# A change to a kernel

A Trainium2 kernel in raw Bass. Each change is traced through the code before it is run; then its result is given, and at the end why.

## The inputs

From the reference program:

~~~python
D_MODEL = 1024
BATCH = 1
SEQ = 512
DEPTH = 1
DEC_BATCH = 8
DEC_SEQ = 8
PAST_LEN = 1024
PAGE_SIZE = 128
H_NSA = 8
DK = 64
G_KV = 2
HPG = H_NSA // G_KV
KV_SLOTS = 4
CMP_STRIDE = 16
CMP_BLOCK = 2 * CMP_STRIDE
SLC_BLOCK = 64
N_SELECT = 16
WINDOW = 512
Q_BLOCK = 128
H_GLA = 4
DK_GLA = 64
DV_GLA = 128
GATE_RANK = 16
GATE_TAU = 16.0
GLA_CHUNK = 64
N_BUCKETS = 32
MAX_DISTANCE = 128
PEER_HEADS = 8
N_KEYS = 128
N_EXPERTS = N_KEYS * N_KEYS
PEER_QDIM = 256
PEER_TOPK = 16
PEER_BLOCK = 128
EPS = 1e-6
NEG = -1e30
FORCE = 1e4
IN_SIZES = (H_NSA * DK,) + (G_KV * DK,) * 6 + (3 * H_NSA, H_GLA * DK_GLA, H_GLA * DK_GLA, H_GLA * DV_GLA, GATE_RANK, H_GLA * DV_GLA)
D_IN = sum(IN_SIZES)
D_MIX = H_NSA * DK + H_GLA * DV_GLA
kernel_name = 'hybrid_nsa_gla_peer_step'
~~~

The reference program's inputs, by name, type and shape:

~~~text
x_prompt: float32 [1, 512, 1024]
x_sample: float32 [8, 8, 1024]
cache_kv: float32 [80, 128, 4, 2, 64]
cache_win: float32 [8, 512, 2, 2, 64]
state_gla: float32 [8, 4, 64, 128]
page_table: int32 [8, 8]
norm1_g: float32 [1024]
w_in: float32 [1024, 2856]
qn_g: float32 [64]
kn_cmp_g: float32 [64]
kn_slc_g: float32 [64]
kn_win_g: float32 [64]
cmp_w_pos: float32 [2, 2, 32]
cmp_proj: float32 [2, 2, 64, 64]
rel_bias: float32 [32, 8]
nsa_gate_b: float32 [24]
nsa_out_g: float32 [512]
gla_a_up: float32 [16, 256]
gla_a_b: float32 [256]
gla_out_g: float32 [128]
w_out: float32 [1024, 1024]
norm2_g: float32 [1024]
peer_wq: float32 [1024, 2048]
peer_qn_g: float32 [256]
peer_k1: float32 [8, 128, 128]
peer_k2: float32 [8, 128, 128]
peer_u: float32 [16384, 1024]
peer_v: float32 [16384, 1024]
~~~

## The kernel

This version passes the check below. Parts that the changes do not touch are left out, as marked.

~~~python
from contextlib import ExitStack
import numpy as np
import concourse.bass as bass
from concourse import mybir
ALU = mybir.AluOpType
ACT = mybir.ActivationFunctionType
F32 = mybir.dt.float32
F32R = mybir.dt.float32r
BF16 = mybir.dt.bfloat16
I32 = mybir.dt.int32
U32 = mybir.dt.uint32
X = mybir.AxisListType.X
P = 128
D = 1024
KD = D // P
SEQ = 512
DEC_B, DEC_T = 8, 8
NT = SEQ // P + 1
TOK = NT * P
NTOK = SEQ + DEC_B * DEC_T
PAST, PAGE = 1024, 128
NPAGE = PAST // PAGE
H, DK, G, HPG = 8, 64, 2, 4
STRIDE = 16
NSUB = PAGE // STRIDE
WIN = 512
HG, DKG, DVG, RANK = 4, 64, 128, 16
TAU = 16.0
NB, MAXD = 32, 128
PH, NKEY, PQ, TOPK = 8, 128, 256, 16
# ... lines 31 to 33 left out
SIZES = dict(q=H * DK, kc=G * DK, vc=G * DK, ks=G * DK, vs=G * DK, kw=G * DK, vw=G * DK, gate=3 * H,
             qg=HG * DKG, kg=HG * DKG, vg=HG * DVG, al=RANK, rg=HG * DVG)
# ... lines 36 to 41 left out
DMAX = PAST + DEC_T - 1
LVEC = DMAX + P + 1
class Shared:
    pass
def part(S, name, lo=0, hi=NT):
# ... lines 47 to 49 left out
def sb(nc, ctx, name, shape, dt=F32):
    return ctx.enter_context(nc.sbuf_tensor(name, shape, dt))
def load_start(nc, S):
# ... lines 53 to 55 left out
    with nc.Block() as block:
        @block.sync
        def _(sp):
# ... lines 59 to 61 left out
            sp.dma_start(S.ident[:], S.c_ident[:, :]).then_inc(s_in, 16)
# ... lines 63 to 71 left out
def norm_transposed(nc, S, tag, x, xn, gain, out_T):
    with ExitStack() as ctx:
        stat = sb(nc, ctx, f"{tag}_stat", [P, 2, NT])
        gcol = sb(nc, ctx, f"{tag}_gcol", [P, KD])
        s_g = nc.alloc_semaphore(f"{tag}_gain_loaded")
# ... lines 77 to 81 left out
        s_ev = nc.alloc_semaphore(f"{tag}_chunk_moved")
        with nc.Block() as block:
            @block.sync
            def _(sp):
                with nc.allow_non_contiguous_dma(reason="1024 gains, one per partition and chunk"):
                    sp.dma_start(gcol[:], gain.rearrange("(k p) -> p k", p=P)).then_inc(s_g, 16)
            @block.scalar
            def _(act):
# ... lines 90 to 95 left out
                act.wait_ge(s_g, 16)
                for k in range(KD):
                    act.wait_ge(s_tr, k + 1)
                    act.activation(out_T[:, k, :], S.ps2[:, k % 4, 0:TOK], ACT.Copy,
                                   scale=gcol[:, k:k + 1]).then_inc(s_ev, 1)
# ... lines 101 to 110 left out
            def _(pe):
                pe.wait_ge(s_xn, NT)
                for k in range(KD):
                    if k >= 4:
                        pe.wait_ge(s_ev, k - 3)
                    for t in range(NT):
                        last = pe.transpose(S.ps2[:, k % 4, t * P:(t + 1) * P], xn[:, t, k * P:(k + 1) * P], S.ident[:])
                    last.then_inc(s_tr, 1)
def project_in(nc, S):
    with ExitStack() as ctx:
# ... lines 121 to 131 left out
        with nc.Block() as block:
            @block.tensor
            def _(pe):
                pe.wait_ge(s_w, 16 * KD)
                with pe.Fori(0, PCH) as c:
                    for t in range(NT):
                        pe.wait_ge(s_free, c * NT + t + 1)
                        for k in range(KD):
                            mm = pe.matmul(S.ps[:, t, 0:PCW], hT[:, k, t * P:(t + 1) * P],
                                           w[:, k, bass.ds(c * PCW, PCW)], start=(k == 0), stop=(k == KD - 1))
                        mm.then_inc(s_mm, 1)
            @block.vector
            def _(dve):
                dve.sem_inc(s_free, NT)
                with dve.Fori(0, PCH) as c:
                    for t in range(NT):
                        dve.wait_ge(s_mm, c * NT + t + 1)
                        dve.tensor_copy(S.pj[:, t, bass.ds(c * PCW, PCW)], S.ps[:, t, 0:PCW]).then_inc(s_free, 1)
def head_norms(nc, S):
    with ExitStack() as ctx:
        sq = sb(nc, ctx, "qk_sq", [P, NT, 12, DK])
        ms = sb(nc, ctx, "qk_ms", [P, NT, 12])
        rs = sb(nc, ctx, "qk_rs", [P, NT, 12])
        gb = sb(nc, ctx, "gate_b", [P, 3 * H])
        s_gb = nc.alloc_semaphore("gate_bias_loaded")
# ... lines 157 to 169 stand in the diff
                sp.dma_start(S.kv_prompt[0].rearrange("(t p) a g d -> p t (a g d)", p=P), kv(0, 4)).then_inc(s_out, 16)
                sp.dma_start(S.kv_sample.rearrange("b t a g d -> (b t) (a g d)"), kv(4, 5)[0:64, 0, :]).then_inc(s_out, 16)
                sp.dma_start(S.win_prompt[0].rearrange("(t p) a g d -> p t (a g d)", p=P), wv(0, 4)).then_inc(s_out, 16)
                sp.dma_start(S.win_sample[:, 0:WIN - DEC_T].rearrange("b t a g d -> b (t a g d)"),
                             S.cache_win[:, DEC_T:WIN].rearrange("b t a g d -> b (t a g d)")).then_inc(s_out, 16)
# ... lines 175 to 181 stand in the diff
                    v = src.rearrange("p t (h d) -> p t h d", d=DK)
                    dve.tensor_tensor(sq[:, :, lo:hi, :], v, v, ALU.mult)
                dve.drain()
                dve.tensor_reduce(ms[:], sq[:], X, ALU.add)
                dve.drain()
# ... lines 187 to 190 left out
                dve.tensor_tensor(S.gates[:], part(S, "gate"),
                                  gb[:].unsqueeze(1).to_broadcast([P, NT, 3 * H]), ALU.add).then_inc(s_zg, 1)
                dve.wait_ge(s_rs, 1)
                for lo, hi, src in ((0, 8, q), (8, 10, ks), (10, 12, kw)):
                    v = src.rearrange("p t (h d) -> p t h d", d=DK)
                    dve.tensor_tensor(sq[:, :, lo:hi, :], v,
                                      rs[:, :, lo:hi].unsqueeze(3).to_broadcast([P, NT, hi - lo, DK]), ALU.mult)
# ... lines 198 to 202 left out
                for i, lo, dst in ((1, 8, ks), (2, 10, kw)):
                    dve.tensor_tensor(dst.rearrange("p t (h d) -> p t h d", d=DK), sq[:, :, lo:lo + 2, :],
                                      S.gains[:, i:i + 1, :].unsqueeze(1).to_broadcast([P, NT, 2, DK]), ALU.mult)
                dve.drain().then_inc(s_fin, 1)
            @block.scalar
            def _(act):
# ... lines 209 to 226 stand in the diff
        s_rv = nc.alloc_semaphore("bias_vec_stored")
        s_t = nc.alloc_semaphore("bias_tiles_loaded")
        s_tr = nc.alloc_semaphore("qk_block_transposed")
        s_ea = nc.alloc_semaphore("qk_even_block_moved")
        s_ed = nc.alloc_semaphore("qk_odd_block_moved")
        s_gl = nc.alloc_semaphore("sample_gates_loaded")
        s_gs = nc.alloc_semaphore("sample_gates_stored")
        s_fl = nc.alloc_semaphore("bias_rows_flipped")
        s_fe = nc.alloc_semaphore("bias_rows_moved")
        scuts = [(a, min(a + 512, PAST + DEC_T)) for a in range(0, PAST + DEC_T, 512)]
        NFLIP = H + len(scuts)
        cuts = [(a, min(a + 512, LVEC)) for a in range(0, LVEC, 512)]
        sources = [S.qp[:, :, j * P:(j + 1) * P] for j in range(4)] + [part(S, "ks"), part(S, "kw")]
        targets = [S.qT[:, j, :] for j in range(4)] + [S.ksT[:], S.kwT[:]]
# ... lines 241 to 258 stand in the diff
                sp.dma_start(flipped[:], bass.AP(S.rv_t, DMAX - 384 - (P - 1), [[1, P], [LVEC, H], [1, 512]])).then_inc(s_t, 16)
                for bb in range(2):
                    for h in range(H):
                        lo = bb * 64 + h * DEC_T
                        sp.dma_start(sflip[lo:lo + DEC_T, :],
                                     bass.AP(S.rv_t, h * LVEC + DMAX - PAST - (DEC_T - 1),
# ... lines 265 to 277 stand in the diff
                dve.wait_ge(s_mm, 1)
                for i, (a, b) in enumerate(cuts):
                    dve.tensor_copy(vec[:, a:b], S.ps[0:H, 5 + i, 0:b - a])
                dve.drain().then_inc(s_vec, 1)
                dve.tensor_tensor(S.w16[:].rearrange("p a b n -> p (a b) n"),
                                  wpos[:].rearrange("p a b -> p (a b)").unsqueeze(2).to_broadcast([P, 8, NSUB]),
                                  msub[:].unsqueeze(1).to_broadcast([P, 8, NSUB]), ALU.mult)
                for i in (1, 3, 5):
                    dve.wait_ge(s_tr, i + 1)
                    dve.tensor_copy(targets[i], S.ps2[:, i % 2, 0:TOK]).then_inc(s_ed, 1)
                for i in range(NFLIP):
                    dve.wait_ge(s_fl, i + 1)
                    dst = S.toep[:, i, :] if i < H else S.sbias[:, scuts[i - H][0]:scuts[i - H][1]]
                    dve.tensor_copy(dst, S.ps[:, i % 2, 0:dst.shape[-1]]).then_inc(s_fe, 1)
            @block.scalar
            def _(act):
                for i in (0, 2, 4):
                    act.wait_ge(s_tr, i + 1)
                    act.activation(targets[i], S.ps2[:, i % 2, 0:TOK], ACT.Copy).then_inc(s_ea, 1)
            @block.tensor
            def _(pe):
                pe.wait_ge(s_neg, 1)
                pe.wait_ge(s_c, 16 * (7 + NSUB))
                for i, (a, b) in enumerate(cuts):
                    mm = pe.matmul(S.ps[0:H, 5 + i, 0:b - a], relb[:], onehot[:, a:b], start=True, stop=True)
                mm.then_inc(s_mm, 1)
                for i, src in enumerate(sources):
                    if i >= 2:
                        pe.wait_ge(s_ed if i % 2 else s_ea, i // 2)
                    for t in range(NT):
                        tr = pe.transpose(S.ps2[:, i % 2, t * P:(t + 1) * P], src[:, t, :], S.ident[:])
                    tr.then_inc(s_tr, 1)
                pe.wait_ge(s_t, 16 * (1 + 2 * H))
                pe.wait_ge(s_ea, 3)
                pe.wait_ge(s_ed, 3)
                for i in range(NFLIP):
                    if i >= 2:
                        pe.wait_ge(s_fe, i - 1)
                    src = flipped[:, i, :] if i < H else sflip[:, scuts[i - H][0]:scuts[i - H][1]]
                    pe.matmul(S.ps[:, i % 2, 0:src.shape[-1]], flips[:, 0 if i < H else 1, :], src,
                              start=True, stop=True).then_inc(s_fl, 1)
def prompt_compress(nc, S):
    N, T = 31, 4
    with ExitStack() as ctx:
# ... lines 322 to 331 left out
        with nc.Block() as block:
            @block.tensor
            def _(pe):
# ... lines 335 to 348 left out
                pe.transpose(S.ps[:, 3, 0:N], kc[:].rearrange("p g e -> p (g e)"), S.ident[0:N, 0:N]).then_inc(s_pe, 1)
# ... lines 350 to 376 left out
def prompt_attention(nc, S):
# ... lines 378 to 380 left out
    with ExitStack() as ctx:
# ... lines 382 to 386 left out
        s_q = nc.alloc_semaphore("pa_query_ready")
# ... lines 388 to 397 left out
        with nc.Block() as block:
            @block.tensor
            def _(pe):
# ... lines 401 to 407 left out
                def turn(j, u):
# ... lines 409 to 412 left out
                    for k0 in range(0, width(u), P):
                        n = min(P, width(u) - k0)
                        tr = pe.transpose(S.ps[0:n, 2 + u % 2, k0:k0 + P], p[:, u % 2, k0:k0 + n], S.ident[:])
                    tr.then_inc(s_tr, 1)
# ... lines 417 to 431 left out
                with pe.Fori(0, HPG) as j:
                    pe.wait_ge(s_q, j + 1)
# ... lines 434 to 441 left out
            def _(dve):
                def logits(j, u):
                    t, g, kind = units[u]
                    w = width(u)
                    if kind == "cmp":
                        lo = 415 - P * t
# ... lines 448 to 475 left out
                with dve.Fori(0, HPG) as j:
                    dve.tensor_copy(q[:], S.qT[:, bass.ds(j, 1), 0:SEQ].rearrange("p a n -> p (a n)")).then_inc(s_q, 1)
# ... lines 478 to 484 left out
            def _(act):
                with act.Fori(0, HPG) as j:
                    for k in range(NU + 1):
# ... lines 488 to 494 left out
                        if k >= 1:
# ... lines 496 to 501 left out
                            act.activation(pT[0:n, u % 2, 0:w], S.ps[0:n, 2 + u % 2, 0:w], ACT.Copy).then_inc(s_pt, 1)
def settle(pe, S):
    pe.transpose(S.ps[:, 2, 384:512], S.ident[:], S.ident[:])
def sample_attention(nc, S):
    NC, K1, KW = 63, PAST + DEC_T, WIN + DEC_T
    NSLC = 17
    with ExitStack() as ctx:
# ... lines 509 to 513 left out
        kT = sb(nc, ctx, "sa_kT", [P, 2, K1])
# ... lines 515 to 547 left out
        with nc.Block() as block:
            @block.sync
            def _(sp):
                sp.dma_start(pt[:], S.page_table.rearrange("b n -> (b n)").unsqueeze(0)).then_inc(m["pages_loaded"], 16)
                sp.wait_ge(m["pages_loaded"], 16)
                with sp.Fori(0, 2) as rr:
                    for par in range(2):
                        s_ld = m["even_loaded"] if par == 0 else m["odd_loaded"]
                        sp.wait_ge(m["round_read"], rr * 2 + par + 1)
                        for bb in range(2):
                            b = rr * 4 + par * 2 + bb
                            for n in range(NPAGE):
                                page = sp.value_load(pt[0:1, bass.ds(b * NPAGE + n, 1)], min_val=0,
                                                     max_val=S.cache_kv.shape[0] - 1)
                                sp.dma_start(kv[:, par, bb, n, :],
                                             S.cache_kv[bass.ds(page, 1)].rearrange("a p s g d -> p (a s g d)")).then_inc(s_ld, 16)
                            sp.dma_start(wn[:, par, bb, :, :],
                                         S.cache_win[bass.ds(b, 1)].rearrange("a (n p) s g d -> p (a n) (s g d)", p=P)).then_inc(s_ld, 16)
                            sp.dma_start(vn[:, par, bb, 0, :],
                                         S.kv_sample[bass.ds(b, 1), :, 3].rearrange("a t g d -> t (a g d)")).then_inc(s_ld, 16)
                            sp.dma_start(vn[:, par, bb, 1, :],
                                         S.win_sample[bass.ds(b, 1), WIN - DEC_T:WIN, 1].rearrange("a t g d -> t (a g d)")).then_inc(s_ld, 16)
            @block.tensor
            def _(pe):
                with pe.Fori(0, 2) as rr:
                    for par in range(2):
# ... lines 574 to 583 left out
                        for f in range(6):
# ... lines 585 to 587 left out
                            for i in range(4):
                                src = (kv[:, par, bb, part3 * 4 + i, 2 * P:3 * P] if part3 < 2 else wn[:, par, bb, i, 0:P])
                                tr = pe.transpose(S.ps[:, 4 + f % 2, i * P:(i + 1) * P], src, S.ident[:])
                            tr.then_inc(m["bank_transposed"], 1)
# ... lines 592 to 602 left out
                        for bb in range(2):
                            tr = pe.transpose(S.ps[:, 4, bb * P:bb * P + NC], kc[:, bb].rearrange("p g e -> p (g e)"),
                                              S.ident[0:NC, 0:NC])
                        tr.then_inc(m["kc_transposed"], 1)
# ... lines 607 to 621 left out
                        pe.matmul(S.ps[:, 6, 0:NC], S.grp[:], lc[:], start=True, stop=True).then_inc(m["group_summed"], 1)
                        pe.transpose(S.ps[0:NC, 4, 256:384], lc[:], S.ident[:]).then_inc(m["cmp_turned"], 1)
                        pe.wait_ge(m["exp_ready"], r1)
                        for f in range(4):
# ... lines 626 to 630 left out
                            if f < 3:
                                for i in range(4):
                                    src = ls[:, (4 * f + i) * P:(4 * f + i + 1) * P] if f < 2 else lw[:, i * P:(i + 1) * P]
                                    tr = pe.transpose(bank[:, i * P:(i + 1) * P], src, S.ident[:])
                            else:
                                pe.transpose(bank[0:DEC_T, 0:P], ls[:, PAST:K1], S.ident[:])
                                tr = pe.transpose(bank[0:DEC_T, P:2 * P], lw[:, WIN:KW], S.ident[:])
                            tr.then_inc(m["turn_bank"], 1)
# ... lines 639 to 656 left out
            def _(dve):
                dve.sem_inc(m["round_read"], 2)
                dve.memset(pext[:], 0.0)
                with dve.Fori(0, 2) as rr:
                    for par in range(2):
# ... lines 662 to 735 left out
                        for f in (1, 3):
                            dve.wait_ge(m["turn_bank"], (rr * 2 + par) * 4 + f + 1)
                            dve.wait_ge(m["turn_moved"], (rr * 2 + par) * 4 + f)
                            if f == 1:
                                dve.tensor_copy(kT[:, 0, 512:PAST], S.ps[:, 5, :]).then_inc(m["turn_moved"], 1)
                            else:
                                dve.tensor_copy(pTn[:].rearrange("p a n -> p (a n)"), S.ps[0:DEC_T, 5, 0:256]).then_inc(m["turn_moved"], 1)
# ... lines 743 to 754 left out
            def _(act):
                with act.Fori(0, 2) as rr:
                    for par in range(2):
                        r1 = rr * 2 + par + 1
                        for f in range(6):
# ... lines 760 to 762 left out
                            act.activation(dst, S.ps[:, 4 + f % 2, :], ACT.Copy).then_inc(m["bank_moved"], 1)
# ... lines 764 to 770 left out
                        for f in (0, 2):
                            act.wait_ge(m["turn_bank"], (rr * 2 + par) * 4 + f + 1)
                            if f == 0:
                                act.activation(kT[:, 0, 0:512], S.ps[:, 4, :], ACT.Copy).then_inc(m["turn_moved"], 1)
                            else:
                                act.wait_ge(m["turn_moved"], (rr * 2 + par) * 4 + f)
                                act.activation(wT[:, 0, 0:WIN], S.ps[:, 4, :], ACT.Copy).then_inc(m["turn_moved"], 1)
# ... lines 778 to 791 left out
def gla_inputs(nc, S):
    with ExitStack() as ctx:
# ... lines 794 to 806 left out
        with nc.Block() as block:
# ... lines 808 to 818 left out
            def _(pe):
                for t in range(NT):
                    tr = pe.transpose(S.ps2[0:RANK, 0, t * P:(t + 1) * P],
                                      S.pj[:, t, COL["al"]:COL["al"] + RANK], S.ident[:])
                tr.then_inc(s_tr, 1)
                for i, (_, c) in enumerate(blocks):
                    if i >= 1:
                        pe.wait_ge(s_mv, i + 1)
                    for t in range(NT):
                        tr = pe.transpose(S.ps2[:, 1, t * P:(t + 1) * P], S.pj[:, t, c:c + P], S.ident[:])
                    tr.then_inc(s_tr, 1)
# ... lines 830 to 835 left out
            def _(dve):
                dve.wait_ge(s_tr, 1)
                dve.tensor_copy(alT[:], S.ps2[0:RANK, 0, 0:TOK]).then_inc(s_mv, 1)
                for i, (dst, _) in enumerate(blocks):
                    dve.wait_ge(s_tr, i + 2)
                    dve.tensor_copy(dst, S.ps2[:, 1, 0:TOK]).then_inc(s_mv, 1)
# ... lines 842 to 860 left out
def gla_chunks(nc, S):
    GRP, NG, CLAMP, QS = 8, P // 8, 40.0, DKG ** -0.5
    with ExitStack() as ctx:
# ... lines 864 to 889 left out
        s_out = nc.alloc_semaphore("gc_states_stored")
# ... lines 891 to 952 left out
        with nc.Block() as block:
            @block.vector
            def _(dve):
# ... lines 956 to 984 left out
                for a in range(2):
                    g2 = S.gs[:, a].rearrange("p b v -> p (b v)")
                    dve.tensor_tensor(g2, g2, S.ps2[:, a, :] if a == 0 else S.ps2[:, 3, :], ALU.add)
# ... lines 988 to 994 left out
            def _(pe):
# ... lines 996 to 1010 left out
                for h in range(HG):
                    a, r = h // 2, slice(64 * (h % 2), 64 * (h % 2) + 64)
                    pe.matmul(S.ps[:, h, 2 * P:3 * P], at[:, h, :], S.pj[:, CH, V + h * DVG:V + (h + 1) * DVG], start=True, stop=False)
                    for b in range(DEC_B):
                        mm = pe.matmul(S.ps[:, h, 2 * P:3 * P], qb[r, a, b, :], S.gs[r, a, b, :], start=False, stop=(b == DEC_B - 1))
                mm.then_inc(s_o, 1)
                for a in range(2):
                    pe.wait_ge(s_vb, a + 1)
                    out = S.ps2[:, 0, :] if a == 0 else S.ps2[:, 3, :]
# ... lines 1020 to 1024 left out
            @block.sync
            def _(sp):
                sp.wait_ge(s_sv, CH)
                sp.dma_start(S.gla_prompt[0].rearrange("(a h) k v -> (h k) a v", a=2), st[:]).then_inc(s_out, 16)
                sp.wait_ge(s_new, 1)
# ... lines 1030 to 1035 stand in the diff
        gain = sb(nc, ctx, "gf_gain", [P, DVG])
        st = sb(nc, ctx, "gf_st", [P, 2, NT, HG])
        s_ld = nc.alloc_semaphore("gf_loaded")
        s_inv = nc.alloc_semaphore("gf_inverse_ready")
        s_rt = nc.alloc_semaphore("gf_root_ready")
# ... lines 1041 to 1068 left out
def mix_out(nc, S):
    with ExitStack() as ctx:
        w = sb(nc, ctx, "w_out_sb", [P, KD, D])
        mixT = sb(nc, ctx, "mixT", [P, KD, TOK])
        gcol = sb(nc, ctx, "mo_gain", [P, KD])
        st = sb(nc, ctx, "mo_st", [P, 2, NT])
        junk = sb(nc, ctx, "mo_junk", [P, H * DK])
        s_w = nc.alloc_semaphore("mo_loaded")
        s_g = nc.alloc_semaphore("mo_gains_loaded")
# ... lines 1078 to 1083 left out
        s_ev = nc.alloc_semaphore("mo_chunk_moved")
        s_mm = nc.alloc_semaphore("mo_bank_ready")
        s_free = nc.alloc_semaphore("mo_bank_free")
        with nc.Block() as block:
            @block.sync
            def _(sp):
                with nc.allow_non_contiguous_dma(reason="512 gains, one per partition and chunk"):
                    sp.dma_start(gcol[:, 0:4], S.nsa_out_g.rearrange("(k p) -> p k", p=P)).then_inc(s_g, 16)
# ... lines 1092 to 1097 left out
            def _(act):
# ... lines 1099 to 1104 left out
                act.wait_ge(s_g, 16)
                for k in range(KD):
                    act.wait_ge(s_tr, k + 1)
                    act.activation(mixT[:, k, :], S.ps2[:, k % 4, 0:TOK], ACT.Copy,
                                   scale=gcol[:, k:k + 1] if k < 4 else 1.0).then_inc(s_ev, 1)
            @block.vector
            def _(dve):
# ... lines 1112 to 1122 left out
                with dve.Fori(0, 2) as c:
                    for t in range(NT):
                        dve.wait_ge(s_mm, c * NT + t + 1)
                        x = S.x1[:, t, bass.ds(c * 512, 512)]
                        dve.tensor_tensor(x, S.ps[:, t, :], x, ALU.add).then_inc(s_free, 1)
            @block.tensor
            def _(pe):
                pe.wait_ge(s_xn, 1)
                for k in range(KD):
                    if k >= 4:
                        pe.wait_ge(s_ev, k - 3)
                    for t in range(NT):
                        tr = pe.transpose(S.ps2[:, k % 4, t * P:(t + 1) * P], S.mix[:, t, k * P:(k + 1) * P], S.ident[:])
                    tr.then_inc(s_tr, 1)
                pe.wait_ge(s_ev, KD)
                pe.wait_ge(s_w, 16 * (KD + 2))
                with pe.Fori(0, 2) as c:
                    for t in range(NT):
                        pe.wait_ge(s_free, c * NT + t + 1)
                        for k in range(KD):
                            mm = pe.matmul(S.ps[:, t, :], mixT[:, k, t * P:(t + 1) * P], w[:, k, bass.ds(c * 512, 512)],
                                           start=(k == 0), stop=(k == KD - 1))
                        mm.then_inc(s_mm, 1)
ROWS = [P] * (NT - 1) + [DEC_B * DEC_T]
GONE = -3e38
def peer_select(nc, S):
    HALF = PQ // 2
    with ExitStack() as ctx:
        wq = sb(nc, ctx, "ps_wq", [P, 2, KD, PQ])
        kk = sb(nc, ctx, "ps_keys", [P, 2, 2, HALF])
        kT = sb(nc, ctx, "ps_keysT", [P, 2, NKEY])
        gcol = sb(nc, ctx, "ps_gain", [P, 2])
        qg = sb(nc, ctx, "ps_qg", [P, 2, NTOK])
        sq = sb(nc, ctx, "ps_sq", [P, 2, NTOK])
# ... lines 1157 to 1166 left out
        cab = sb(nc, ctx, "ps_cab", [P, 2, NT, TOPK], U32)
        caf = sb(nc, ctx, "ps_caf", [P, 2, NT, TOPK])
        hot = sb(nc, ctx, "ps_hot", [P, NT * TOPK, TOPK])
        s_g = nc.alloc_semaphore("ps_gain_loaded")
        s_ld = [nc.alloc_semaphore("ps_even_head_loaded"), nc.alloc_semaphore("ps_odd_head_loaded")]
        s_q = nc.alloc_semaphore("ps_query_summed")
        s_qg = nc.alloc_semaphore("ps_query_scaled")
        s_sq = nc.alloc_semaphore("ps_squares_ready")
        s_kt = nc.alloc_semaphore("ps_keys_transposed")
        s_ke = nc.alloc_semaphore("ps_keys_moved")
        s_ss = nc.alloc_semaphore("ps_squares_summed")
        s_iv = nc.alloc_semaphore("ps_inverse_ready")
        s_rt = nc.alloc_semaphore("ps_root_ready")
        s_sc = nc.alloc_semaphore("ps_scores_summed")
        s_sv = nc.alloc_semaphore("ps_scores_moved")
        score = S.ps[:, 4:7, :].rearrange("p a (b n) -> p (a b) n", b=2)
        with nc.Block() as block:
            @block.sync
            def _(sp):
                with nc.allow_non_contiguous_dma(reason="256 gains, one per partition and half"):
                    sp.dma_start(gcol[:], S.peer_qn_g.rearrange("(a p) -> p a", p=P)).then_inc(s_g, 16)
                with sp.Fori(0, PH // 2) as i:
                    for par in range(2):
                        h = i * 2 + par
                        sp.wait_ge(s_sv, h + 1)
                        sp.dma_start(wq[:, par], S.peer_wq[:, bass.ds(h * PQ, PQ)].rearrange("(k p) n -> p k n", p=P)).then_inc(s_ld[par], 16)
                        sp.dma_start(kk[:, par, 0], S.peer_k1[bass.ds(h, 1)].rearrange("a k d -> (a k) d")).then_inc(s_ld[par], 16)
                        sp.dma_start(kk[:, par, 1], S.peer_k2[bass.ds(h, 1)].rearrange("a k d -> (a k) d")).then_inc(s_ld[par], 16)
            @block.tensor
            def _(pe):
                with pe.Fori(0, PH // 2) as i:
                    for par in range(2):
                        n = i * 2 + par + 1
                        pe.wait_ge(s_ld[par], (i + 1) * 48)
                        for a in range(2):
                            for lo, hi in ((0, SEQ), (SEQ, NTOK)):
                                for k in range(KD):
                                    mm = pe.matmul(S.ps2[:, a, lo:hi], wq[:, par, k, a * HALF:(a + 1) * HALF],
                                                   S.h2T[:, k, lo:hi], start=(k == 0), stop=(k == KD - 1))
                        mm.then_inc(s_q, 1)
                        pe.wait_ge(s_sv, n + 1)
# ... lines 1208 to 1220 stand in the diff
                                mm = pe.matmul(score[0:m, t, a * NKEY:(a + 1) * NKEY], qg[:, a, t * P:t * P + m], kT[:, a],
                                               start=True, stop=True)
# ... lines 1223 to 1231 stand in the diff
            def _(dve):
                for buf in (rs, sc, sc2, val, idf, cand, cand2, best):
                    dve.memset(buf[:], 0.0)
                dve.memset(idx[:], 0)
# ... lines 1236 to 1250 stand in the diff
                    dve.drain()
                    dve.reciprocal(rs[:, 0, 0:NT - 1], rs[:, 0, 0:NT - 1])
                    dve.reciprocal(rs[0:ROWS[-1], 0, NT - 1:NT], rs[0:ROWS[-1], 0, NT - 1:NT])
                    dve.drain().then_inc(s_iv, 1)
                def head(h, more):
# ... lines 1256 to 1274 left out
                    dve.tensor_copy(S.best[:, :, bass.ds(h, 1), :].rearrange("p t h k -> p t (h k)"), best[:])
# ... lines 1276 to 1278 left out
                    for a in range(2):
# ... lines 1280 to 1285 left out
                        dve.tensor_reduce(S.sel[:, a, :, bass.ds(h, 1), :].rearrange("p t h k -> p t (h k)"), h4, X, ALU.add)
# ... lines 1287 to 1305 left out
def peer_gates(nc, S):
    with ExitStack() as ctx:
# ... lines 1308 to 1312 left out
        s_ev = nc.alloc_semaphore("pg_block_moved")
        b3 = S.best[:].rearrange("p t h k -> p (t h) k")
        srcs = [S.sel[:, 0], S.sel[:, 1], S.best[:]]
        with nc.Block() as block:
            @block.vector
            def _(dve):
# ... lines 1319 to 1325 left out
                for i in range(3):
                    dve.wait_ge(s_tr, i + 1)
                    dve.tensor_copy(S.selT[:, i, :], S.ps2[:, i, 0:NTOK]).then_inc(s_ev, 1)
# ... lines 1329 to 1333 left out
            def _(pe):
                pe.wait_ge(s_gt, 1)
                for i, src in enumerate(srcs):
                    for t in range(NT):
                        tr = pe.transpose(S.ps2[:, i, t * P:(t + 1) * P], src[:, t].rearrange("p h k -> p (h k)"), S.ident[:])
                    tr.then_inc(s_tr, 1)
NBLK = 64
BLOCKS = NTOK // NBLK
def peer_gate_matrix(nc, S):
    STEP = 8
    ITS = NBLK // (2 * STEP)
    with ExitStack() as ctx:
# ... lines 1346 to 1351 left out
        s_ev = nc.alloc_semaphore("gm_bank_moved")
        s_st = [nc.alloc_semaphore(f"gm_block{i}_stored") for i in range(3)]
        with nc.Block() as block:
            @block.vector
            def _(dve):
                dve.sem_inc(s_mm, 4)
                with dve.Fori(0, NTOK // (2 * STEP)) as i:
                    for par in range(2):
# ... lines 1360 to 1363 left out
                        for j in range(STEP):
                            n = m * STEP + j
                            dve.tensor_scalar(o2[:, par, j], S.iota[:], S.selT[:, 1, bass.ds(n, 1)],
                                              S.selT[:, 2, bass.ds(n, 1)], ALU.is_equal, ALU.mult).then_inc(s_o2, 1)
# ... lines 1368 to 1381 left out
            def _(act):
                act.sem_inc(s_ev, 4)
                with act.Fori(0, BLOCKS // 3) as b:
                    for part in range(3):
                        act.wait_ge(s_st[part], b * 16 + 16)
                        with act.Fori(0, ITS) as i:
                            for q in range(4):
                                act.wait_ge(s_mm, (b * 3 + part) * 4 * ITS + i * 4 + q + 5)
                                act.activation(gt[:, part, :, bass.ds(i * 2 * STEP + q * 4, 4)],
                                               S.ps[:, q, :].rearrange("p (j n) -> p n j", j=4), ACT.Copy).then_inc(s_ev, 1)
# ... lines 1392 to 1402 left out
def peer_experts(nc, S):
    GS = 2
    NG = NKEY // GS
    HALF = NTOK // 2
    PASSES = [(0, 0), (0, 1), (1, 0)]
    with ExitStack() as ctx:
# ... lines 1409 to 1433 left out
        s_out = nc.alloc_semaphore("y_stored")
# ... lines 1435 to 1440 left out
        with nc.Block() as block:
            @block.sync
            def _(sp):
                def load(gr, par):
                    sp.dma_start(u[:, par], u_v[:, bass.ds(gr * GS, GS), :]).then_inc(s_u[par], 16)
                    sp.dma_start(g[:, par].rearrange("p b s n -> p b (s n)"),
                                 S.gm_dram[:, :, bass.ds(gr * GS, GS), :].rearrange("b p s n -> p b (s n)")).then_inc(s_u[par], 16)
                    sp.dma_start(v[:, par], v_v[:, bass.ds(gr * GS, GS), :]).then_inc(s_v[par], 16)
# ... lines 1449 to 1459 left out
                sp.dma_start(S.y_prompt[0].rearrange("(t p) d -> p t d", p=P), S.x1[:, 0:NT - 1, :]).then_inc(s_out, 16)
                sp.dma_start(S.y_sample.rearrange("b t d -> (b t) d"), S.x1[0:64, NT - 1, :]).then_inc(s_out, 16)
                sp.wait_ge(s_out, 32)
            @block.tensor
            def _(pe):
                def turn(n, par, s):
                    pe.wait_ge(s_ul, n * 2 + 1)
                    for k in range(KD):
                        tr = pe.transpose(S.ps[:, k // 4, (k % 4) * P:(k % 4 + 1) * P], u[:, par, s, k * P:(k + 1) * P], S.ident[:])
                        if k % 4 == 3:
                            tr.then_inc(s_tr, 1)
# ... lines 1471 to 1517 left out
            def _(act):
                def high(n, slot):
                    for half in range(2):
                        act.wait_ge(s_tr, n * 2 + half + 1)
                        act.activation(uT[:, slot, 0, half * 4:half * 4 + 4, :].rearrange("p k n -> p (k n)"),
                                       S.ps[:, half, :], ACT.Copy).then_inc(s_uh, 1)
                def group(gr, par, fills, free, last=False):
                    for s in range(GS):
# ... lines 1526 to 1537 left out
                        act.activation(vs[:, par, 0, s, :], v[:, par, s, :], ACT.Copy).then_inc(s_vh, 1)
                act.sem_inc(s_ge, 1)
                act.activation(hs[:, 0], S.h2T[:, :, 0:NTOK], ACT.Copy).then_inc(s_hh, 1)
# ... lines 1541 to 1556 left out
            def _(dve):
# ... lines 1558 to 1591 left out
                dve.tensor_tensor(hs[:, 1], S.h2T[:, :, 0:NTOK], hs[:, 0].bitcast(F32), ALU.subtract).then_inc(s_hl, 1)
# ... lines 1593 to 1599 left out
def constants():
# ... lines 1601 to 1612 left out
    misc = np.zeros((P, 40), np.float32)
# ... lines 1614 to 1621 left out
    flips = np.stack([np.eye(P)[::-1], np.kron(np.eye(P // 8), np.eye(8)[::-1])]).astype(np.float32)
# ... lines 1623 to 1636 left out
SCRATCH = [("rv", (H, LVEC)), ("gate", (DEC_B * DEC_T, 3 * H)), ("gm", (BLOCKS, P, NKEY, NBLK)), ("osa", (DEC_B, DEC_T, H, DK))]
def program(nc, S):
    with ExitStack() as ctx:
        S.ident = sb(nc, ctx, "ident", [P, P])
        S.ones = sb(nc, ctx, "ones", [P, 1])
        S.gains = sb(nc, ctx, "gains", [P, 4, DK])
        S.gates = sb(nc, ctx, "gates", [P, NT, 3 * H])
        S.ps = ctx.enter_context(nc.psum_tensor("ps", [P, 8, 512], F32))
        S.ps2 = S.ps[:].rearrange("p (a b) n -> p a (b n)", b=2)
        S.iota = sb(nc, ctx, "iota", [P, NKEY])
        S.mix = sb(nc, ctx, "mix", [P, NT, D])
        S.onsa, S.ogla = S.mix[:, :, 0:H * DK], S.mix[:, :, H * DK:D]
        S.x = S.mix
        with ExitStack() as c0:
            token_mixers(nc, S, c0)
        S.x1 = sb(nc, ctx, "x1", [P, NT, D])
        mix_out(nc, S)
        S.h2T = sb(nc, ctx, "h2T", [P, KD, TOK])
        norm_transposed(nc, S, "norm2", S.x1, S.mix, S.norm2_g, S.h2T)
        with ExitStack() as c0:
            S.selT = sb(nc, c0, "selT", [P, 3, NTOK])
# ... lines 1658 to 1665 left out
def token_mixers(nc, S, ctx):
    S.pj = sb(nc, ctx, "pj", [P, NT, D_IN])
    load_start(nc, S)
    project_in(nc, S)
    with ExitStack() as c2:
        S.qT = sb(nc, c2, "qT", [P, 4, TOK])
        S.ksT = sb(nc, c2, "ksT", [P, TOK])
        S.kwT = sb(nc, c2, "kwT", [P, TOK])
        S.cproj = sb(nc, c2, "cproj", [P, 2, DK])
        S.grp = sb(nc, c2, "grp", [P, P])
        S.misc = sb(nc, c2, "misc", [P, 40])
        S.w16 = sb(nc, c2, "w16", [P, 4, 2, NSUB])
        S.sbias = sb(nc, c2, "sbias", [P, PAST + DEC_T])
        S.grow = sb(nc, c2, "grow", [P, 4, 3])
        with ExitStack() as c3:
            S.toep = sb(nc, c3, "toep", [P, H, 512])
            S.vc = sb(nc, c3, "vc", [32, P])
# ... lines 1683 to 1688 stand in the diff
            prompt_attention(nc, S)
        sample_attention(nc, S)
    with ExitStack() as c2:
        S.gq = sb(nc, c2, "gq", [P, 2, TOK])
        S.gk = sb(nc, c2, "gk", [P, 2, TOK])
        S.gb = sb(nc, c2, "gb", [P, 2, TOK])
        S.gs = sb(nc, c2, "gs", [P, 2, DEC_B, DVG])
        S.gmask = sb(nc, c2, "gmask", [P, 2, P])
        S.seqof = sb(nc, c2, "seqof", [P, DEC_B])
# ... lines 1698 to 1700 left out
def kernel(**inputs):
# ... lines 1702 to 1709 left out
    S = Shared()
    (S.x_prompt, S.x_sample, S.cache_kv, S.cache_win, S.state_gla, S.page_table, S.norm1_g, S.w_in, S.qn_g,
     S.kn_cmp_g, S.kn_slc_g, S.kn_win_g, S.cmp_w_pos, S.cmp_proj, S.rel_bias, S.nsa_gate_b, S.nsa_out_g,
     S.gla_a_up, S.gla_a_b, S.gla_out_g, S.w_out, S.norm2_g, S.peer_wq, S.peer_qn_g, S.peer_k1, S.peer_k2,
     S.peer_u, S.peer_v) = (dram[n] for n in INPUTS)
    (S.c_reset, S.c_gmask, S.c_seqof, S.c_flips, S.c_ident, S.c_bucket, S.c_sub, S.c_group, S.c_misc, S.c_iota) = (dram[n] for n in CONSTANTS)
    (S.y_prompt, S.y_sample, S.kv_prompt, S.kv_sample, S.win_prompt, S.win_sample, S.gla_prompt, S.gla_sample) = (nc.dram_tensor("out_" + n, shape, F32, kind="ExternalOutput").ap() for n, shape in OUTPUTS)
    (S.rv_t, S.gate_t, S.gm_t, S.osa_t) = (nc.dram_tensor(n, shape, F32, kind="Internal") for n, shape in SCRATCH)
    S.rv_dram = S.rv_t.ap()
    S.gate_dram = S.gate_t.ap()
    S.gm_dram = S.gm_t.ap()
    S.osa_dram = S.osa_t.ap()
# ... lines 1722 to 1724 left out
~~~

## The check

Each version is built for the chip and then run in the instruction-level simulator with its race detector on. The run must end, and the outputs must be finite and agree with the reference within bounds. A version can fail by a data race, a semaphore race, a deadlock, NaN or inf, wrong values, a read of memory that it has not written, or a refusal by the build. The simulator fills memory that was never written with NaN and refuses most reads of bytes that still belong to an earlier tile.

## Change 1, to the kernel above

~~~diff
--- before.py
+++ after.py
@@ -157,13 +157,14 @@
         s_inv = nc.alloc_semaphore("qk_inverse_ready")
         s_rs = nc.alloc_semaphore("qk_rstd_ready")
         s_zg = nc.alloc_semaphore("gate_logits_ready")
-        s_out = nc.alloc_semaphore("kv_out_written")
+        s_out = S.s_kv_out = nc.alloc_semaphore("kv_out_written")
         s_fin = nc.alloc_semaphore("qk_normed")
         q, ks, kw = part(S, "q"), part(S, "ks"), part(S, "kw")
         with nc.Block() as block:
             @block.sync
             def _(sp):
                 sp.dma_start(gb[:], S.nsa_gate_b.partition_broadcast(P)).then_inc(s_gb, 16)
+                setup_loads(nc, S, sp)
                 sp.wait_ge(s_fin, 1)
                 kv = lambda lo, hi: S.pj[:, lo:hi, COL["kc"]:COL["kc"] + 512]
                 wv = lambda lo, hi: S.pj[:, lo:hi, COL["kw"]:COL["kw"] + 256]
@@ -175,7 +176,6 @@
                 for b in range(DEC_B):
                     sp.dma_start(S.win_sample[b, WIN - DEC_T:WIN].rearrange("t a g d -> t (a g d)"),
                                  wv(4, 5)[b * DEC_T:(b + 1) * DEC_T, 0, :]).then_inc(s_out, 16)
-                sp.wait_ge(s_out, 16 * (4 + DEC_B))
             @block.vector
             def _(dve):
                 for lo, hi, src in ((0, 8, q), (8, 10, ks), (10, 12, kw)):
@@ -209,18 +209,35 @@
                 act.wait_ge(s_inv, 1)
                 act.activation(rs[:], ms[:], ACT.Sqrt).then_inc(s_rs, 1)
                 act.wait_ge(s_zg, 1)
+                act.activation(S.gate_hj[:].rearrange("p (h j) -> p j h", j=3),
+                               S.gates[:, NT - 1, :].rearrange("p (j h) -> p j h", j=3), ACT.Sigmoid)
+                act.drain()
                 act.activation(S.gates[:], S.gates[:], ACT.Sigmoid)
+def setup_buffers(nc, S, ctx):
+    S.relb = sb(nc, ctx, "relb", [NB + 1, H])
+    S.onehot = sb(nc, ctx, "bucket_onehot", [NB + 1, LVEC])
+    S.wpos = sb(nc, ctx, "wpos", [P, 4, 2])
+    S.msub = sb(nc, ctx, "msub", [P, NSUB])
+    S.flips = sb(nc, ctx, "flips", [P, 2, P])
+    S.s_bias_in = nc.alloc_semaphore("bias_inputs_loaded")
+def setup_loads(nc, S, sp):
+    sp.dma_start(S.relb[0:NB, :], S.rel_bias[:, :]).then_inc(S.s_bias_in, 16)
+    sp.dma_start(S.onehot[:], S.c_bucket[:, :]).then_inc(S.s_bias_in, 16)
+    sp.dma_start(S.msub[:], S.c_sub[:, :]).then_inc(S.s_bias_in, 16)
+    sp.dma_start(S.cproj[:, :, :], S.cmp_proj.rearrange("k g d e -> (g d) k e")).then_inc(S.s_bias_in, 16)
+    sp.dma_start(S.grp[:], S.c_group[:, :]).then_inc(S.s_bias_in, 16)
+    sp.dma_start(S.misc[:], S.c_misc[:, :]).then_inc(S.s_bias_in, 16)
+    sp.dma_start(S.flips[:], S.c_flips.rearrange("a p n -> p a n")).then_inc(S.s_bias_in, 16)
+    with nc.allow_non_contiguous_dma(reason="position weights, one per partition"):
+        for r in range(NSUB):
+            sp.dma_start(S.wpos[r * STRIDE:(r + 1) * STRIDE, :, :],
+                         S.cmp_w_pos.rearrange("k g (h j) -> j (k g) h", j=STRIDE)).then_inc(S.s_bias_in, 16)
 def attention_setup(nc, S):
     with ExitStack() as ctx:
-        relb = sb(nc, ctx, "relb", [NB + 1, H])
-        onehot = sb(nc, ctx, "bucket_onehot", [NB + 1, LVEC])
         vec = sb(nc, ctx, "bias_vec", [H, LVEC])
-        wpos = sb(nc, ctx, "wpos", [P, 4, 2])
-        msub = sb(nc, ctx, "msub", [P, NSUB])
         flipped = sb(nc, ctx, "toep_flipped", [P, H, 512])
         sflip = sb(nc, ctx, "sbias_flipped", [P, PAST + DEC_T])
-        flips = sb(nc, ctx, "flips", [P, 2, P])
-        s_c = nc.alloc_semaphore("bias_inputs_loaded")
+        relb, onehot, wpos, msub, flips, s_c = S.relb, S.onehot, S.wpos, S.msub, S.flips, S.s_bias_in
         s_neg = nc.alloc_semaphore("mask_row_set")
         s_mm = nc.alloc_semaphore("bias_vec_summed")
         s_vec = nc.alloc_semaphore("bias_vec_ready")
@@ -241,18 +258,7 @@
         with nc.Block() as block:
             @block.sync
             def _(sp):
-                sp.dma_start(relb[0:NB, :], S.rel_bias[:, :]).then_inc(s_c, 16)
-                sp.dma_start(onehot[:], S.c_bucket[:, :]).then_inc(s_c, 16)
-                sp.dma_start(msub[:], S.c_sub[:, :]).then_inc(s_c, 16)
-                sp.dma_start(S.cproj[:, :, :], S.cmp_proj.rearrange("k g d e -> (g d) k e")).then_inc(s_c, 16)
-                sp.dma_start(S.grp[:], S.c_group[:, :]).then_inc(s_c, 16)
-                sp.dma_start(S.misc[:], S.c_misc[:, :]).then_inc(s_c, 16)
-                sp.dma_start(flips[:], S.c_flips.rearrange("a p n -> p a n")).then_inc(s_c, 16)
-                with nc.allow_non_contiguous_dma(reason="position weights, one per partition"):
-                    for r in range(NSUB):
-                        sp.dma_start(wpos[r * STRIDE:(r + 1) * STRIDE, :, :],
-                                     S.cmp_w_pos.rearrange("k g (h j) -> j (k g) h", j=STRIDE)).then_inc(s_c, 16)
-                sp.dma_start(S.gate_dram[:, :], S.gates[0:64, 4, :]).then_inc(s_gs, 16)
+                sp.dma_start(S.gate_dram[:, :], S.gate_hj[0:64, :]).then_inc(s_gs, 16)
                 sp.wait_ge(s_vec, 1)
                 sp.dma_start(S.rv_dram[:, :], vec[:]).then_inc(s_rv, 16)
                 sp.wait_ge(s_rv, 16)
@@ -265,13 +271,13 @@
                                              [[1, DEC_T], [1, PAST + DEC_T]])).then_inc(s_t, 16)
                 sp.wait_ge(s_gs, 16)
                 with nc.allow_non_contiguous_dma(reason="24 gates of each sample token to their rows"):
-                    for r in range(4):
-                        for bb in range(2):
-                            for h in range(H):
-                                lo = bb * 64 + h * DEC_T
-                                sp.dma_start(S.grow[lo:lo + DEC_T, r, :],
-                                             bass.AP(S.gate_t, (2 * r + bb) * DEC_T * 24 + h, [[24, DEC_T], [8, 3]])).then_inc(s_gl, 16)
-                sp.wait_ge(s_gl, 16 * 8 * H)
+                    for bb in range(2):
+                        for h in range(H):
+                            lo = bb * 64 + h * DEC_T
+                            sp.dma_start(S.grow[lo:lo + DEC_T, :, :],
+                                         bass.AP(S.gate_t, bb * DEC_T * 24 + 3 * h,
+                                                 [[24, DEC_T], [2 * DEC_T * 24, 4], [1, 3]])).then_inc(s_gl, 16)
+                sp.wait_ge(s_gl, 16 * 2 * H)
             @block.vector
             def _(dve):
                 dve.memset(relb[NB:NB + 1, :], NEG).then_inc(s_neg, 1)
@@ -1030,6 +1036,7 @@
                 for a in range(2):
                     sp.dma_start(S.gla_sample.rearrange("b (a h) k v -> a (h k) b v", a=2)[a], S.gs[:, a]).then_inc(s_out, 16)
                 sp.wait_ge(s_out, 48)
+                sp.wait_ge(S.s_kv_out, 16 * (4 + DEC_B))
 def gla_finish(nc, S):
     with ExitStack() as ctx:
         sq = sb(nc, ctx, "gf_sq", [P, NT, HG * DVG])
@@ -1208,13 +1215,13 @@
                         for a in range(2):
                             tr = pe.transpose(S.ps[:, 7, a * P:(a + 1) * P], kk[:, par, a], S.ident[:])
                         tr.then_inc(s_kt, 1)
-                        pe.wait_ge(s_ke, n)
                         pe.wait_ge(s_sq, n)
                         for t, m in enumerate(ROWS):
                             for a in range(2):
                                 mm = pe.matmul(S.ps[0:m, 7, 256 + t:257 + t], sq[:, a, t * P:t * P + m], S.ones[:],
                                                start=(a == 0), stop=(a == 1))
                         mm.then_inc(s_ss, 1)
+                        pe.wait_ge(s_ke, n)
                         pe.wait_ge(s_qg, n)
                         for t, m in enumerate(ROWS):
                             for a in range(2):
@@ -1223,9 +1230,15 @@
                         mm.then_inc(s_sc, 1)
             @block.scalar
             def _(act):
+                act.wait_ge(s_g, 16)
                 with act.Fori(0, PH) as h:
                     act.wait_ge(s_q, h + 1)
                     act.activation(sq[:], S.ps2[:, 0:2, 0:NTOK], ACT.Square).then_inc(s_sq, 1)
+                    for a in range(2):
+                        act.activation(qg[:, a, :], S.ps2[:, a, 0:NTOK], ACT.Copy, scale=gcol[:, a:a + 1])
+                    act.drain().then_inc(s_qg, 1)
+                    act.wait_ge(s_kt, h + 1)
+                    act.activation(kT[:], S.ps[:, 7, 0:256].rearrange("p (a n) -> p a n", a=2), ACT.Copy).then_inc(s_ke, 1)
                     act.wait_ge(s_iv, h + 1)
                     act.activation(rs[:, 1, :], rs[:, 0, :], ACT.Sqrt).then_inc(s_rt, 1)
             @block.vector
@@ -1236,15 +1249,7 @@
                 dve.memset(ci[:], 0)
                 dve.drain()
                 dve.sem_inc(s_sv, 2)
-                dve.wait_ge(s_g, 16)
                 def query(h):
-                    dve.wait_ge(s_q, h + 1)
-                    dve.wait_ge(s_sq, h + 1)
-                    for a in range(2):
-                        dve.tensor_scalar(qg[:, a, :], S.ps2[:, a, 0:NTOK], gcol[:, a:a + 1], None, ALU.mult)
-                    dve.drain().then_inc(s_qg, 1)
-                    dve.wait_ge(s_kt, h + 1)
-                    dve.tensor_copy(kT[:], S.ps[:, 7, 0:256].rearrange("p (a n) -> p a n", a=2)).then_inc(s_ke, 1)
                     dve.wait_ge(s_ss, h + 1)
                     for rows, t0, t1 in ((P, 0, NT - 1), (ROWS[-1], NT - 1, NT)):
                         dve.tensor_scalar(rs[0:rows, 0, t0:t1], S.ps[0:rows, 7, 256 + t0:256 + t1], 1.0 / PQ, EPS, ALU.mult, ALU.add)
@@ -1683,6 +1688,8 @@
             S.kcT = sb(nc, c3, "kcT", [P, 32])
             with ExitStack() as c4:
                 S.qp = sb(nc, c4, "qp", [P, NT, H * DK])
+                S.gate_hj = sb(nc, c4, "gate_hj", [P, 3 * H])
+                setup_buffers(nc, S, c4)
                 head_norms(nc, S)
                 attention_setup(nc, S)
             prompt_compress(nc, S)
~~~

### Trace

1. Hunks in the diff's order.
 - head_norms: `s_out` is also named `S.s_kv_out`, `setup_loads` runs on the sync queue, and `sp.wait_ge(s_out, 16 * (4 + DEC_B))` is removed.
 - head_norms scalar: an extra Sigmoid writes `S.gate_hj`, followed by a drain.
 - `setup_buffers` and `setup_loads` are new: relb, onehot, wpos, msub, flips and semaphore `S.s_bias_in`.
 - attention_setup: those loads are gone, the gate store reads `S.gate_hj`, and the `grow` loads drop from 64 to 16.
 - gla_chunks sync: a wait on `S.s_kv_out` for 192 is added.
 - peer_select tensor: `pe.wait_ge(s_ke, n)` moves below the squares sum.
 - peer_select scalar and vector: the qg scaling and the kT copy move from VectorE to ScalarE.
 - token_mixers: `gate_hj` and the setup buffers are allocated in c4.

2. Setup loads. Seven single loads plus NSUB = 8 weight loads give 15 increments of 16, so 240. The tensor queue waits for `16 * (7 + NSUB)` = 240, which needs all of them. `relb[0:NB]` gets rows 0..31 by DMA and the memset writes row 32, so they are disjoint. S.cproj, S.grp and S.misc are allocated in c2, before head_norms. The vector queue's own wait for wpos and msub is in left-out lines.

3. Space. onehot grows the head_norms footprint by LVEC * 4 = 1160 * 4 = 4640 bytes, and flips adds 1024. Large residents are pj at 5 * 2856 * 4 = 57120, mix 20480, qT 10240, toep 16384 and qp 10240, with sq 15360. That is far under about 208 KiB, so no total is needed.

4. Gate layout. Is the permutation right? The source is read at j*8+h and the destination written at h*3+j. The store writes 64 rows of 24. The load starts at `bb * DEC_T * 24 + 3 * h` with steps 24, 384 and 1. For r = 3, bb = 1, h = 7, token d, j, it reads 192 + 21 + 24d + 1152 + j. Token (2*3+1)*8+d = 56+d has row offset 1344 + 24d, and 1344 + 21 + j is the same number. The shapes [8, 4, 3] match. The new count is 2 * 8 = 16 loads, 256, equal to `16 * 2 * H`. The first Sigmoid reads S.gates before the in-place one writes it, and `act.drain()` stands between them. Layout and count agree.

5. The removed output wait. In head_norms four large stores and eight small ones go out: `sp.dma_start(S.kv_sample.rearrange(...)...).then_inc(s_out, 16)` and, per b, `S.win_sample[b, WIN - DEC_T:WIN]`. Before the change the sync queue held at 16 * 12 = 192 before the block ended. Now nothing holds it there. Who reads those DRAM bytes before gla_chunks?

6. sample_attention does. Its sync block issues `sp.dma_start(vn[:, par, bb, 0, :], S.kv_sample[bass.ds(b, 1), :, 3]...)` and `sp.dma_start(vn[:, par, bb, 1, :], S.win_sample[bass.ds(b, 1), WIN - DEC_T:WIN, 1]...)`. On the first trip, rr = 0, par = 0, bb = 0, b = 0: the waits passed are `pages_loaded` at 16 and `round_read` at 1, the latter met by `dve.sem_inc(m["round_read"], 2)`. Neither counts the stores. The last trip, rr = 1, par = 1, bb = 1, b = 7, waits for `round_read` at 4, again no count of the stores.

7. Could another wait in between cover them? The attention_setup sync lines wait on s_vec, s_rv, s_gs and s_gl. Of these s_rv, s_gs and s_gl count other DMAs, and s_vec counts VectorE work. The name `S.s_kv_out` is created by this diff and, outside head_norms, is used only in the gla_chunks hunk; `s_out` inside head_norms was local, so unchanged left-out lines of other functions cannot wait on it. gla_chunks runs after sample_attention.

8. Does the shared sync queue order store before load? The Trainium skill's DMA page states that two DMAs through the same engine or queue are not ordered for write then read, and that only the full completion semaphore shows the data has landed. Engine progress through attention_setup and the prompt blocks makes late landing improbable in time, yet time alone is not an ordering. The store of `kv_sample` and the load into vn touch the same DRAM bytes, a write and a read, with no wait on `S.s_kv_out` between them. Whether a block's exit adds a DMA drain is not printed; the explicit waits ending other sync blocks suggest it does not.

9. Reads of pj by the same stores: is pj rewritten before the gla_chunks wait? The printed lines after s_fin only read it. The gla_chunks wait stands before later buffers replace pj, so that source side stays protected as far as printed.

10. peer_select, bank 7. PE transposes keys into `S.ps[:, 7, a * P:(a + 1) * P]` and increments s_kt. It then waits only for `s_sq` n before writing `S.ps[0:m, 7, 256 + t:257 + t]`. ScalarE at head 0 does Square (s_sq 1), two qg copies, a drain, waits s_kt 1, then reads `S.ps[:, 7, 0:256]`. With s_sq at 1 and s_kt at 1, PE's ten sum matmuls and the ScalarE read of the same bank are both free to run. The old order had `pe.wait_ge(s_ke, n)` between them.

11. The columns are disjoint (0:256 against 256:261), so do they matter? The PSUM page of the Trainium skill says a TensorE write and a ScalarE read in one bank and quadrant at once raise a collision, disjoint columns included. The same opening exists between ScalarE's kT read and VectorE's read of columns 256..260, released by s_ss alone. This recurs on every head: head 4 and head 7 have the same waits with n = 5 and n = 8. It is an unordered pair.

12. Remaining peer_select points. Can ScalarE overwrite qg or kT while PE still reads head h? It first waits `s_q` h + 2 for the next head, which PE raises after the score matmuls of head h in its in-order stream. ps2 banks 0..3 are rewritten only after PE passed `s_qg` n, which follows Square and both copies. Bank 7 is retransposed after `s_sv` n + 1; for n = 2 that is 3, which needs head 1's scores moved. `s_g` is now waited for on the scalar queue, where gcol is read.

13. Deadlock? PE gives s_q and s_kt without needing s_ke; ScalarE then gives s_sq, s_qg and s_ke without s_ss; s_ss releases DVE, whose s_iv releases the Sqrt. No cycle forms.

14. Weighing. Values and counts trace right. Two places stand out: the DRAM outputs read back in sample_attention, met first, with no wait on `S.s_kv_out` before them, and bank 7 in peer_select, which lacks an edge on every head. Both would belong to the race class, and a race detector working from semaphore edges should stop at one of them. The remaining doubt is whether a block exit orders DMAs and whether same-bank accesses on disjoint columns are flagged. The forecast is a data race.

Verdict before the run: it fails with a data race (chance of passing: 9 in 100).

### Result

The version failed with a data race.

~~~text
PsumBankConflict: PSUM bank conflict (core 0): Activation READ(ps) and the earlier PE WRITE(ps) both use PSUM bank 7, partitions 0-31, and nothing orders them: the earlier instruction is PE instruction #2126 and engine Activation is only synchronized with PE instructions through #2118.
Prior Instruction I-4493 :  PE Matmult out=[dt.float32@ps_set+3843:[[4096, 128], [1, 1]]] in=[dt.float32@ones_set:[[1, 128], [1, 1]], dt.float32@ps_sq_set+960:[[1152, 128], [1, 128]]] start_tensor_calc=False stop_tensor_calc=True tile_size=(128, 128) tile_position=(0, 0) 
Current Instruction I-4587 : ACT Activation wait:S[ps_keys_transposed]>=R[Activation_tmp_4579] out=[dt.float32@ps_keysT_set:[[256, 128], [1, 256]]] in=[dt.float32@ps_set+3584:[[4096, 128], [1, 256]], 0, 1, 0] func=ActivationFunctionType.Copy  update:S[ps_keys_moved]++1
~~~

## Trying a fix

Step 10 found it. PE #2126 writes `ps` column 3843 = 7*512 + 259, the t = 3, a = 1 sum, eight matmuls past #2118. I-4587 reads 3584..3839. The moved `pe.wait_ge(s_ke, n)` is put back before the sums; steps 5-8's sample reads also get a wait for the store count.

~~~diff
--- before.py
+++ after.py
@@ -557,4 +557,5 @@
                 sp.dma_start(pt[:], S.page_table.rearrange("b n -> (b n)").unsqueeze(0)).then_inc(m["pages_loaded"], 16)
                 sp.wait_ge(m["pages_loaded"], 16)
+                sp.wait_ge(S.s_kv_out, 16 * (4 + DEC_B))
                 with sp.Fori(0, 2) as rr:
                     for par in range(2):
@@ -1216,4 +1217,5 @@
                             tr = pe.transpose(S.ps[:, 7, a * P:(a + 1) * P], kk[:, par, a], S.ident[:])
                         tr.then_inc(s_kt, 1)
+                        pe.wait_ge(s_ke, n)
                         pe.wait_ge(s_sq, n)
                         for t, m in enumerate(ROWS):
@@ -1222,5 +1224,4 @@
                                                start=(a == 0), stop=(a == 1))
                         mm.then_inc(s_ss, 1)
-                        pe.wait_ge(s_ke, n)
                         pe.wait_ge(s_qg, n)
                         for t, m in enumerate(ROWS):
~~~

The sums now follow ScalarE's read of bank 7, and VectorE's later read follows both through `s_ss`. ScalarE raises `s_ke` from `s_q` and `s_kt` alone, so no cycle forms. The added wait asks for 192, exactly the 12 stores already issued, and orders the sample reads of `kv_sample` and `win_sample`. No buffer is added. What remains is a fault in left-out lines or one later in the kernel that this stop hid. Chance of passing: 90 in 100.

The patched version passed the check.

The run confirms that putting `pe.wait_ge(s_ke, n)` first cures the bank 7 fault; a chip was not tried. The sums no longer overlap the kT copy, and that one move of the change is taken back. The check did not ask for the `S.s_kv_out` wait. The forecast's "from `s_q` and `s_kt` alone" is false: `act.wait_ge(s_g, 16)` and the previous head's `s_iv` precede too, still without a cycle.

## Why change 1 failed

The Trainium skill's PSUM page gives the rule: two engines on one bank and quadrant need an order, disjoint columns included. Before the change the PE waited for the keys' move ahead of the sums, and VectorE made both bank 7 reads in its own queue. On a chip the sums and the read can overlap if the squares are already done; the page gives error 1004 and mostly wrong read data.

The trace in hindsight. The forecast of a data race was right. Steps 10 and 11 decided it.

Step 2 is false where it puts the vector queue's own wait for wpos and msub in left-out lines. The vector block of attention_setup is printed whole and has no such wait. Its `dve.wait_ge(s_mm, 1)` covers both loads, since the PE raises `s_mm` only after it has waited for all 240.

Step 12 is false: "for n = 2 that is 3, which needs head 1's scores moved". Heads count from 0 there, and `dve.sem_inc(s_sv, 2)` gives 2, so 3 needs head 0's scores. The increment itself is likely in left-out lines.

Step 14 calls the DRAM readback "met first", but the check reported bank 7, though sample_attention runs earlier. The failing version lacked that wait and was not flagged for it; the patched version adds it. Whether a block exit orders the stores rested on a guess in step 8; by the skill's DMA page a shared queue does not.

The doubt about disjoint columns is settled: they are flagged. The ScalarE and VectorE pair on bank 7 is ordered in the patched version, through the PE's wait for the keys' move and then `s_ss`.

To carry over. When a wait is moved below later writes, or a PSUM read is moved to another engine, list every access by bank and quadrant between the old and new place of the wait; two engines on disjoint columns of one bank and quadrant still need an order.
